# A change to a kernel

A Trainium2 kernel in raw Bass. Each change is traced through the code before it is run; then its result is given, and at the end why.

## The inputs

From the reference program:

~~~python
D_MODEL = 1024
BATCH = 1
SEQ = 512
DEPTH = 1
MIX_WIDTH = D_MODEL
CONV_WIDTH = MIX_WIDTH // 2
CONV_GROUPS = 8
CONV_K = 3
RET_WIDTH = MIX_WIDTH - CONV_WIDTH
RET_HEADS = 4
RET_HEAD_DIM = RET_WIDTH // RET_HEADS
RET_CHUNK = 128
ROPE_BASE = 10000.0
D_FF = 4 * D_MODEL
NORM_EPS = 1e-6
IN_COLS = 3 * CONV_WIDTH + 4 * RET_WIDTH
HEAD_DIM = 64
N_FOX_HEADS = 8
N_DSA_HEADS = 8
N_IDX_HEADS = 4
IDX_DIM = 64
TOPK_MAX = 256
Q_BLOCK = 128
N_BUCKETS = 32
MAX_DISTANCE = 128
D_FF_2 = 4 * D_MODEL
EPS = 1e-6
FOX_W = N_FOX_HEADS * HEAD_DIM
DSA_W = N_DSA_HEADS * HEAD_DIM
SPLIT_SIZES = [
    FOX_W, FOX_W, FOX_W,
    N_FOX_HEADS,
    DSA_W, DSA_W, DSA_W,
    N_IDX_HEADS * IDX_DIM,
    IDX_DIM,
    N_IDX_HEADS,
    D_MODEL, D_MODEL,
]
D_IN = int(sum(SPLIT_SIZES))
SPLIT_POINTS = [int(v) for v in np.cumsum(SPLIT_SIZES)[:-1]]
_drawn_inputs = setup_inputs
def setup_inputs(seed=0):
    out = dict(first_inputs(seed))
    for name, value in second_inputs(seed + 1).items():
        if name != "x":
            out[name + "_2"] = value
    return out
def setup_inputs(seed=0):
    import zlib
    import numpy as np
    out = dict(_drawn_inputs(seed))
    spreads = {}
    factors = {'ret_norm_g': 2.887,
     'g_norm1_2': 5.156,
     'b_forget_2': 7.234,
     'g_norm2_2': 3.928,
     'g_final_2': 2.906}
    for name, (base, spread) in spreads.items():
        noise = np.random.default_rng([zlib.crc32(name.encode()), seed]).standard_normal(out[name].shape)
        drawn = base * np.exp(spread * noise) if base else spread * noise
        out[name] = __import__('jax').numpy.asarray(drawn.astype(out[name].dtype))
    for name, factor in factors.items():
        out[name] = (out[name] * factor).astype(out[name].dtype)
    return out
~~~

## The kernel

This version passes the check below. Parts that the changes do not touch are left out, as marked.

~~~python
from contextlib import ExitStack
import concourse.bass as bass
import numpy as np
from concourse import mybir
F32 = mybir.dt.float32
F32R = mybir.dt.float32r
BF16 = mybir.dt.bfloat16
ALU = mybir.AluOpType
ACT = mybir.ActivationFunctionType
P = 128
T = 512
NT = T // P
D = 1024
KC = D // P
QW = D // 2
NQ = QW // P
DFF = 4 * D
NF = DFF // D
HEADS = 8
HD = 64
IDX_HEADS = 4
TOPK = min(256, T // 4)
EPS = 1e-6
SLOTS = 4
AHEAD = 2
BUCKETS = 32
NREL = T + P
MASKED = -3.0e38
TAKEN = -3.4e38
SA, SB, TR, OU = 4, 5, 6, 7
# ... lines 31 to 41 left out
VAT = {}
# ... lines 43 to 46 left out
NVEC = _n
# ... lines 48 to 52 left out
MLPS = ["mlp", "mlp2"]
# ... lines 54 to 56 left out
TAT = {}
_n = 0
for _name, _cols in TABS:
    TAT[_name] = _n
    _n += _cols
NTAB = _n
SMALL = TAT["onehot"]
# ... lines 64 to 94 left out
def wait(eng, sem, n):
    if not isinstance(n, int) or n > 0:
        eng.wait_ge(sem, n)
class Stage:
    def __init__(self, before, n, k, dmas=()):
# ... lines 100 to 105 left out
    def turn(self, s, i):
        return self.base[s] + i
    def landed(self, s, i):
        return self.raws[s] + 16 * self.dmas[s] * (i + 1)
def build(nc, tab, x, norm1_g, w_in, conv_w, conv_norm_g, ret_norm_g, w_out, norm2_g, w_up, w_down,
# ... lines 111 to 121 left out
    st_idx = Stage(st_mlp, 1, 3, [1, 1, 3])
# ... lines 123 to 135 left out
    with ctx:
        def sb(name, shape, dt=F32, where=ctx):
            return where.enter_context(nc.sbuf_tensor(name, shape, dt))
        sems = {}
        def sem(name):
            if name not in sems:
                sems[name] = ctx.enter_context(nc.semaphore(name))
            return sems[name]
# ... lines 144 to 154 left out
        small = sb("small", [P, SMALL])
        ident = small[:, TAT["ident"]:TAT["ident"] + P]
        group64 = small[:, TAT["group64"]:TAT["group64"] + P]
        identb, causalb = sb("identb", [P, P], BF16), sb("causalb", [P, P], BF16)
        ones = sb("ones", [P, P])
        epsc, spare = sb("epsc", [P, 1]), sb("spare", [P, 1])
        vec = sb("vec", [P, NVEC])
# ... lines 162 to 165 left out
        bfor = sb("bfor", [HEADS, 1])
        rowsum, rinv, mneg = sb("rowsum", [P, 8]), sb("rinv", [P, 8]), sb("mneg", [P, 8])
        wtok = sb("wtok", [P, NT * IDX_HEADS])
        top8 = sb("top8", [P, 8])
        odd = ExitStack()
        probt_odd = sb("probt_odd", [P, TURNED], where=odd)
        prob_evens = sb("prob_evens", [P, 2, KEYROW], where=odd)
        odd.close()
        nt = sb("nt", [P, 3, T])
        nsq = sb("nsq", [P, 2, T])
        nrs = sb("nrs", [P, T])
# ... lines 177 to 185 stand in the diff
        start.close()
        acc = sb("acc", [P, 6 * D], where=one)
        mix = ExitStack()
        rope = sb("rope", [P, 2, T], where=mix)
        cosr, sinr = rope[:, 0, :], rope[:, 1, :]
        ccs = sb("ccs", [P, T], where=mix)
# ... lines 192 to 199 stand in the diff
        osb, sg, silu = sb("osb", [P, T], where=mix), sb("sg", [P, T], where=mix), sb("silu", [P, T], where=mix)
        prod, ycv = sb("prod", [P, T + 2], where=mix), sb("ycv", [P, T], where=mix)
        r1 = sb("r1", [P, T], where=mix)
        r1sq = qf
# ... lines 204 to 209 stand in the diff
        vtoks = sb("vtoks", [P, 2, NT, QW], where=merge)
        q_up, q_dn = sb("q_up", [P, 4, T], F32R, where=merge), sb("q_dn", [P, 4, T], F32R, where=merge)
        merge.close()
        m_hi, m_lo = sb("m_hi", [P, KC, T], F32R, where=two), sb("m_lo", [P, KC, T], F32R, where=two)
        keys_done = ExitStack()
        gates = sb("gates", [P, 4, T], where=keys_done)
        keys_done.close()
# ... lines 217 to 224 left out
        index = ExitStack()
# ... lines 226 to 236 left out
        ps = ctx.enter_context(nc.psum_tensor("ps", [P, 8, T], F32))
# ... lines 238 to 241 left out
        bank_free = [sem(f"bank_free{s}") for s in range(SLOTS)]
# ... lines 243 to 248 left out
        def _(sp):
# ... lines 250 to 266 left out
            def brow_copy():
                sp.wait_ge(sem("brow_read"), 2)
                sp.dma_start(bias_rows[:, 0:1, :],
                             bass.AP(fbrow[:].tensor, fbrow[:].offset, [fbrow[:].ap[0], [0, 1], [1, NREL]])
                             ).then_inc(sem("brow_out"), 16)
            def brow_spread(j):
                if j == 0:
                    sp.wait_ge(sem("brow_out"), 16)
                h = 2 * j * P * NREL
                sp.dma_start(bass.AP(bias_rows.tensor, h + NREL, [[P * NREL, 2], [NREL, P - 1], [1, NREL]]),
                             bass.AP(bias_rows.tensor, h, [[P * NREL, 2], [0, P - 1], [1, NREL]])
                             ).then_inc(sem("brow_out"), 16)
# ... lines 279 to 288 left out
            for name, n in VECS[1:]:
# ... lines 290 to 294 left out
                else:
# ... lines 296 to 313 stand in the diff
            def ada_load(q, d, i, b):
                sp.wait_ge(sem(f"ada_used{b}"), q * 4 + 2 * d + i + 1)
# ... lines 316 to 329 stand in the diff
                        load(st_mlp, s, q * 4 + i, (whole, cols(w_up, q * D + i * 4 * P + s * P)))
                        if s == 0:
                            ada_load(q, 0, i, 1)
                        if s == 2:
                            ada_load(q, i, 1 - i, 0)
                for i in range(2):
                    for s in range(4):
                        src = w_down.rearrange("(q k p) n -> q p k n", q=NF, p=P)[
                            ds(q, 1), :, :, ds(i * 4 * P + s * P, P)].rearrange("q p k n -> p (q k) n")
                        load(st_mlp, s, q * 4 + 2 + i, (whole, src))
                        if s == 0:
# ... lines 341 to 349 stand in the diff
            load(st_idx, 1, 0, (whole, cols(w_in_2, W2_QI + P)))
            load(st_idx, 2, 0, (lambda d: d[:, :, 0:HD], cols(w_in_2, W2_KI, HD)),
                 (lambda d: d[:, :, HD:HD + HEADS], cols(w_in_2, W2_F, HEADS)),
                 (lambda d: d[:, :, HD + 32:HD + 32 + IDX_HEADS], cols(w_in_2, W2_WI, IDX_HEADS)))
# ... lines 354 to 360 left out
                load(st_att, 1, g, (whole, cols(w_in_2, at_k + g % NQ * P)))
# ... lines 362 to 367 stand in the diff
                else:
                    src = bass.AP(bias_rows.tensor, P - 1 + 2 * (p - NQ) * P * NREL,
# ... lines 370 to 379 stand in the diff
            sp.wait_ge(sem("ada_ready"), 3)
            sp.dma_start(gate_vec.rearrange("(m p) -> p m", p=P), ada[:, 5 * KC:6 * KC], allow_slow_non_contiguous=True
                         ).then_inc(sem("forget_out"), 16)
            for g in range(1, 2 * NQ):
# ... lines 384 to 389 stand in the diff
                else:
                    load(st_bra, 2, m, (lambda d: d[:, 0:NQ, :], cols(w_branch_fox_2, m * P)),
                         (lambda d: d[:, NQ:KC, :], cols(w_branch_dsa_2, m * P)))
            with sp.Fori(0, KC // 4) as i:
# ... lines 394 to 397 left out
            for dst, src in ((gate_row, gate_vec), (gfin_row, g_final_2)):
                sp.dma_start(dst[:], bass.AP(src.tensor, src.offset, [[0, P], [1, D]])).then_inc(sem("rows_in"), 16)
# ... lines 400 to 414 left out
            sp.dma_start(out[0, KEYROW:T, QW:D], otok[:, NT - 1, QW:D]).then_inc(sem("out"), 16)
            sp.wait_ge(sem("out"), 16 * (NT + 1))
        @block.gpsimd
        def _(pool):
            for s in range(1, SLOTS):
                pool.sem_inc(lo_ready[s], 1)
            pool.memset(ones[:], 1.0).then_inc(sem("const"), 1)
            pool.memset(epsc[:], EPS).then_inc(sem("const"), 1)
# ... lines 423 to 446 left out
        def _(pe):
            def unit(st, s, i, r_hi, r_lo, chunk_ready=None, part=(0, KC), cols=P, ks=range(KC), bank=None,
                     opens=True, closes=True):
                bank = s if bank is None else bank
                if opens:
                    pe.wait_ge(lo_ready[s], st.turn(s, i) + 1)
                    wait(pe, bank_free[s], st.turn(s, i))
# ... lines 454 to 462 left out
                if closes:
                    last.then_inc(used[s], 1)
            def square_sum(name, between=None):
                pe.wait_ge(sem("total"), sums_before(name) + KC)
                pe.matmul(ps[:, SA, :], ones[:], nt[:, 2, :], start=True, stop=False)
                if between:
                    between()
# ... lines 470 to 484 stand in the diff
                    last = pe.matmul(ps[:, TR, 2 * i:2 * i + 2], nsq[:, (KC - 1) % 2, i * P:(i + 1) * P], gones[:],
                                     start=False, stop=(i == NT - 1))
                last.then_inc(sem("norm_sum"), 1)
# ... lines 488 to 509 left out
            pe.transpose(ps[:, KC - 1, 0:KC], vrow[0:KC, :], ident[0:KC, 0:KC]).then_inc(sem("gain_turned"), 1)
            def turn_chunks(c):
                pe.wait_ge(sem(f"x_in{c}"), 16)
                for m in (2 * c, 2 * c + 1):
# ... lines 514 to 517 left out
                    for i in range(NT):
                        last = turn_in(i, m)
# ... lines 520 to 530 stand in the diff
                    t = slice(b * P, (b + 1) * P)
                    last = pe.matmul(ps[:, SA, t], kf[:, t], qf[:, t], start=True, stop=True)
                last.then_inc(sem("ret_s"), 1)
                for b in range(NT - 1):
                    last = pe.transpose(ps[:, SB, b * P:(b + 1) * P], kf[:, b * P:(b + 1) * P], ident)
# ... lines 536 to 608 left out
            unit(st_ret, 0, 0, u_hi, u_lo, part=(0, 2), closes=False)
            pe.wait_ge(sem("x_ready"), KC)
            pe.wait_ge(sem("roots_spread"), NT)
            for i in range(NT):
# ... lines 613 to 622 stand in the diff
                ret(j, j - 1)
            def conv_sum(p):
                pe.wait_ge(sem("csq_ready"), p + 1)
                pe.matmul(ps[:, SB, :], group64, nsq[:, 1, :], start=True, stop=True
# ... lines 627 to 676 left out
            def ada_rows(n, at, opens=True, closes=True):
                for g in range(4):
                    j = 4 * n + g
                    last = pe.matmul(ps[32 * g:32 * g + 32, SB, :], pick[:, 32 - at:64 - at], acc[:, j * QW:(j + 1) * QW],
                                     start=opens, stop=closes)
                if closes:
                    last.then_inc(sem("ada_sum"), 1)
            def ada_turned(half):
                pe.wait_ge(sem("arow_ready"), half + 1)
                for b in range(4):
                    last = pe.transpose(ps[:, (OU, SB)[half], b * P:(b + 1) * P], adaw[:, half, b * P:(b + 1) * P], ident)
# ... lines 688 to 690 left out
            ada_rows(0, 0)
            for s in range(4):
                unit(st_mlp, s, NF * 4 - 1, y_hi, y_lo)
# ... lines 694 to 703 stand in the diff
                for k in range(KC):
                    c = slice(k * P, (k + 1) * P)
                    pe.wait_ge(sem("norm_hi"), before("n3") + k + 1)
                    for s in range(2):
                        if k == 0:
                            pe.wait_ge(lo_ready[s], st.turn(s, 0) + 1)
                            wait(pe, bank_free[s], st.turn(s, 0))
                        pe.matmul(ps[:, s, q], w_hi[:, s, c], u_hi[:, k, q], start=(k == 0), stop=False)
                        pe.matmul(ps[:, s, q], w_lo[:, s, c], u_hi[:, k, q], start=False, stop=False)
                    if k == 0:
                        pe.wait_ge(hi_ready[2], st.turn(2, 0) + 1)
                        wait(pe, bank_free[2], st.turn(2, 0))
# ... lines 716 to 729 left out
            def two_units_early(st, i, name):
                for k in range(KC):
                    c = slice(k * P, (k + 1) * P)
                    pe.wait_ge(sem("norm_hi"), before(name) + k + 1)
                    for s in range(2):
                        if k == 0:
                            pe.wait_ge(lo_ready[s], st.turn(s, i) + 1)
                            wait(pe, bank_free[s], st.turn(s, i))
# ... lines 738 to 779 left out
            def t_step(p, n):
                i, hh = n // 2, n % 2
                pe.wait_ge(sem("att_prob"), 8 * p + n + 1)
                wait(pe, sem(f"probt_ready{hh}"), NT * p + i)
# ... lines 784 to 786 left out
            def pv(p, i):
                pe.wait_ge(sem("probt_ready0"), NT * p + i + 1)
                pe.wait_ge(sem("probt_ready1"), NT * p + i + 1)
                if i == 0:
                    wait(pe, sem("att_y"), p)
# ... lines 792 to 799 left out
            def pairs(st, s, i):
                def one(k0):
                    return lambda: unit(st, s, i, u_hi, u_lo, part=(k0, k0 + 2), opens=(k0 == 0), closes=(k0 + 2 == KC))
                return [one(k0) for k0 in range(0, KC, 2)]
            def value_slot(r, s, between=None):
# ... lines 805 to 815 left out
                if s < SLOTS - 1:
                    for kk in range(2):
# ... lines 818 to 823 stand in the diff
                        if between:
                            between()
                else:
                    for i in range(NT):
                        block(0, i)
                        block(1, i).then_inc((sem("values"), used[s])[i == NT - 1], 1)
                        if between and i == 1:
# ... lines 831 to 984 left out
        def _(act):
# ... lines 986 to 999 left out
            def square(name, m, x_sem, x0, n=None):
                n = m if n is None else n
                act.wait_ge(sem(x_sem), x0 + m + 1)
                wait(act, sem("total"), sums_before(name) + m)
                act.activation(nsq[:, n % 2:n % 2 + 1, :], xres[:, ds(m, 1), :], ACT.Square
                               ).then_inc(sem("norm_sq"), 1)
            def row_copy(n, bank, i, c):
                act.wait_ge(sem("x_turned"), KC + n + 1)
                act.activation(xrow[:, i, c * QW:(c + 1) * QW], ps[:, bank, :], ACT.Copy).then_inc(sem("xrow_ready"), 1)
            def ada_row_copy(half):
                act.wait_ge(sem("ada_sum"), 2 * half + 1)
                act.activation(adaw[:, half, 0:QW], ps[:, SB, :], ACT.Copy).then_inc(sem("arow_ready"), 1)
            def norm(name, shift):
                if name == "n3":
                    act.wait_ge(sem("both_sums"), 2)
                    act.activation(rinv[:, 0:NT], mneg[:, 0:NT], ACT.Sqrt).then_inc(sem("norm_root"), 1)
                    act.wait_ge(sem("both_sums"), 3)
                    act.activation(rinv[:, NT:2 * NT], mneg[:, NT:2 * NT], ACT.Sqrt).then_inc(sem("norm_root"), 1)
                    act.wait_ge(sem("both_sums"), 5)
# ... lines 1019 to 1022 left out
                else:
                    row_copy(0, SB, 0, 0)
                    act.wait_ge(sem("norm_sum"), NORMS.index(name))
                    act.activation(nrs[:], ps[:, SA, :], ACT.Sqrt, bias=epsc[:, 0:1], scale=1.0 / D
                                   ).then_inc(sem("norm_root"), 1)
                    for m in range(KC):
                        if m == 0:
                            row_copy(1, TR, 1, 0)
                        act.wait_ge(sem("norm_t"), KC * SHIFTED.index(name) + m + 1)
                        act.activation(u_hi[:, m, :], xg[:, m, :], ACT.Copy).then_inc(sem("norm_hi"), 1)
                        if 2 <= m <= 4:
                            row_copy(m, (OU, 2, 3)[m - 2], (2, 0, 1)[m - 2], (0, 1, 1)[m - 2])
                    return
                for m in range(KC):
                    act.wait_ge(sem("norm_t"), KC * SHIFTED.index(name) + m + 1)
                    act.activation(u_hi[:, m, :], nt[:, m % 3, :], ACT.Identity,
# ... lines 1039 to 1044 stand in the diff
            act.dma_start(vrow[0:KC, :], norm1_g.rearrange("(j p) -> j p", p=P)).then_inc(sem("gain_in"), 16)
            act.dma_start(small[:, P:SMALL], tab[:, P:SMALL]).then_inc(sem("small_in"), 16)
            act.wait_ge(sem("const"), 2)
            fetch_sqrt()
            def first_half(half):
                c = slice(half * QW, (half + 1) * QW)
                act.wait_ge(*((sem("w_first"), 16) if half == 0 else (raw_ready[0], 16)))
                act.activation(w_hi[:, 0, c], raw[:, 0, c], ACT.Copy).then_inc(hi_ready[0], 1)
            def value_evac(st, r, i0=0, i1=NT):
                for i in range(i0, i1):
# ... lines 1055 to 1058 left out
                    if st is st_rv:
                        act.activation(vtok[:, i, :], ps[:, i, :], ACT.Copy, scale=rootc[:, i:i + 1]).then_inc(bank_free[i], 1)
                    else:
                        act.activation(vtoks[:, r - 1, i, :], ps[:, i, :], ACT.Copy).then_inc(bank_free[i], 1)
            first_half(0)
            act.wait_ge(sem("gain_ready"), 1)
            for m in range(KC):
                act.wait_ge(sem("x_turned"), m + 1)
                act.activation(u_hi[:, m, :], ps[:, SA + m % 4, :], ACT.Copy,
                               scale=vec[:, VAT["norm1_g"] + m:VAT["norm1_g"] + m + 1]).then_inc(sem("norm_hi"), 1)
# ... lines 1069 to 1080 left out
            act.activation(rootc[:], rootc[:], ACT.Sqrt, bias=epsc[:, 0:1], scale=1.0 / D
# ... lines 1082 to 1084 left out
            value_evac(st_rv, 0, 0, 2)
            cast(st_ret, 2, 0)
# ... lines 1087 to 1097 stand in the diff
                act.activation(ktok[:], ps[:, SB, 0:KEYROW], ACT.Copy, scale=onward[:, ds(p, 1)]
                               ).then_inc(sem("ktok_ready"), 1)
# ... lines 1100 to 1109 left out
            def ret_hi(p):
                act.wait_ge(sem("ret_y"), p + 1)
                act.activation(y_hi[:, ds(NQ + p, 1), :], nt[:, 1:2, :], ACT.Copy).then_inc(sem("ret_hi"), 1)
            def sigmoid(j):
                act.wait_ge(sem("gate_in"), j + 1)
                wait(act, sem("silu_ready"), j)
# ... lines 1116 to 1160 left out
            for i in range(KC // 4):
                for s in range(4):
# ... lines 1163 to 1166 left out
                    act.wait_ge(sem("vec_ready"), 1)
                    act.activation(u_hi[:, ds(i * 4 + s, 1), :], xres[:, ds(i * 4 + s, 1), :], ACT.Copy,
                                   scale=vec[:, ds(VAT["norm2_g"] + i * 4 + s, 1)]).then_inc(sem("norm_hi"), 1)
# ... lines 1170 to 1264 left out
            def relu(n):
                i = n // IDX_HEADS + 1
                act.wait_ge(sem("idx_s"), n + 1)
                act.activation(ps[:, SA + n % 2, 0:(i + 1) * P], ps[:, SA + n % 2, 0:(i + 1) * P], ACT.Relu,
                               scale=HD ** -0.5).then_inc(sem("relu_ready"), 1)
# ... lines 1270 to 1287 left out
            def turned_last(p):
                act.wait_ge(sem("att_t"), 8 * p + 7)
                wait(act, sem("att_o"), NT * p)
                act.activation(turned(probt_even, NT - 1), ps[:, TURNS[0], :].rearrange("p (j t) -> p j t", t=P), ACT.Copy
                               ).then_inc(sem("probt_ready0"), 1)
            def turned_odd(p, i):
                keys = (i + 1) * P
                act.wait_ge(sem("att_t"), 8 * p + 2 * i + 2)
                wait(act, sem("att_o"), NT * (p - 1) + i + 1)
                act.activation(turned(probt_odd, i), ps[:, TURNS[1], 0:keys].rearrange("p (j t) -> p j t", t=P), ACT.Copy
                               ).then_inc(sem("probt_ready1"), 1)
            def y_evac(p):
                act.wait_ge(sem("att_o"), NT * (p + 1))
                act.activation(y_hi[:, ds(p, 1), :], ps[:, OU:OU + 1, :], ACT.Copy).then_inc(sem("att_hi"), 1)
# ... lines 1302 to 1318 left out
            act.dma_start(forget_rows, nt[0:HEADS, 1, :]).then_inc(sem("forget_out"), 16)
            ahead(st_val, 2, 1)
            ahead(st_val, 3, 1)
            value_evac(st_val, 2)
# ... lines 1323 to 1328 stand in the diff
            q_hi(1, False)
            exps(0, 1)
# ... lines 1331 to 1334 left out
            def gate_copy(s):
                act.wait_ge(used[s], st_bra.turn(s, 0) + 1)
                act.activation(gates[:, s, :], ps[:, s, :], ACT.Copy).then_inc(bank_free[s], 1)
# ... lines 1338 to 1340 left out
            def gate(s, m):
                act.wait_ge(used[s], st_bra.turn(s, m) + 1)
                wait(act, sem("merged"), m - 1)
# ... lines 1344 to 1346 left out
            def m_round(m):
                act.wait_ge(sem("merged"), m + 1)
                act.activation(m_hi[:, m, :], nt[:, 2, :], ACT.Copy).then_inc(sem("m_hi"), 1)
# ... lines 1350 to 1454 left out
        def _(dve):
# ... lines 1456 to 1471 left out
            def norm(name, gain, shift):
# ... lines 1473 to 1476 left out
                                      ).then_inc(sem("both_sums"), 1)
                    dve.wait_ge(sem("both_sums"), 1)
                    dve.scalar_tensor_tensor(mneg[:, 0:NT], g, 1.0 / D, mneg[:, 0:NT], ALU.mult, ALU.add
                                             ).then_inc(sem("both_sums"), 1)
                    dve.tensor_scalar(mneg[:, NT:2 * NT], f, 1.0 / D, EPS, ALU.mult, ALU.add
                                      ).then_inc(sem("both_sums"), 1)
# ... lines 1483 to 1485 left out
                        dve.reciprocal(rinv[:, c], rinv[:, c]).then_inc(sem("both_sums"), 1)
                        if half:
                            break
                        dve.wait_ge(sem("both_sums"), 4)
# ... lines 1490 to 1501 left out
                for m in range(KC):
# ... lines 1503 to 1507 left out
                    else:
                        if m == 0:
                            dve.wait_ge(sem("norm_root"), ROOTED.index(name) + 1)
                            dve.wait_ge(sem("gained"), KC)
                        dve.scalar_tensor_tensor(xg[:, m, :], nrs[:], ada[:, shift + m:shift + m + 1], xg[:, m, :],
                                                 ALU.mult, ALU.add).then_inc(sem("norm_t"), 1)
# ... lines 1514 to 1524 left out
            dve.tensor_copy(identb[:], ident).then_inc(sem("masks"), 1)
            dve.memset(prod[:, 0:2], 0.0).then_inc(sem("masks"), 1)
            dve.wait_ge(sem("gain_turned"), 1)
            dve.tensor_copy(vec[:, 0:KC], ps[:, KC - 1, 0:KC]).then_inc(sem("gain_ready"), 1)
# ... lines 1529 to 1537 left out
            dve.tensor_copy(causalb[:], small[:, TAT["causal"]:TAT["causal"] + P]).then_inc(sem("masks"), 1)
# ... lines 1539 to 1541 left out
            dve.wait_ge(sem("const"), 2)
            for i in range(NT):
# ... lines 1544 to 1550 stand in the diff
            dve.wait_ge(sem("vec_ready"), 1)
            def rotate(s, j, dst):
# ... lines 1553 to 1560 left out
                dve.tensor_tensor(dst[:], dst[:], nt[:, 2, :], ALU.add).then_inc(sem("rotated"), 1)
# ... lines 1562 to 1569 left out
            def ret_states(p):
                dve.wait_ge(sem("ret_o"), 2 * p + 1)
                dve.tensor_copy(state[:, 0, :], ps[:, TR, 0:P]).then_inc(sem("sdec_ready"), 1)
                for b in range(1, NT - 1):
                    dve.wait_ge(sem("sdec_ready"), NT * p + b + 1)
                    dve.scalar_tensor_tensor(state[:, b, :], state[:, b - 1, :], apart[:, ds(p, 1)],
                                             ps[:, TR, b * P:(b + 1) * P], ALU.mult, ALU.add).then_inc(sem("sdec_ready"), 1)
# ... lines 1577 to 1593 left out
            def gate_in(j):
                dve.wait_ge(used[2], st_ret.turn(2, j) + 1)
                wait(dve, sem("ret_y"), j)
# ... lines 1597 to 1618 left out
            def conv_in(j):
                dve.wait_ge(used[0], st_conv.turn(0, j) + 1)
                wait(dve, sem("prod_ready"), j)
# ... lines 1622 to 1628 stand in the diff
            def conv(j):
# ... lines 1630 to 1642 stand in the diff
                dve.tensor_tensor(ycv[:], ycv[:], r1[:], ALU.mult).then_inc(sem("ycv_done"), 1)
            def conv_norm(p):
# ... lines 1645 to 1647 left out
                dve.scalar_tensor_tensor(nt[:, 0, :], ycv[:], vec[:, ds(VAT["conv_norm_g"] + p, 1)], sg[:],
# ... lines 1649 to 1668 left out
            def add(st, n, s, i, m, scale, done):
                dve.wait_ge(used[s], st.turn(s, n) + 1)
                dve.wait_ge(bank_free[s], st.turn(s, n))
                dve.scalar_tensor_tensor(xres[:, ds(m, 1), :], ps[:, s:s + 1, :], scale, xres[:, ds(m, 1), :],
                                         ALU.mult, ALU.add).then_inc(sem(done), 1)
                dve.wait_ge(sem(done), i + 1)
                dve.sem_inc(bank_free[s], 1)
            def ada_piece(q, d, i, b):
# ... lines 1677 to 1683 left out
                else:
                    dve.scalar_tensor_tensor(a, adaw[:, b, :], c, a, ALU.mult, ALU.add).then_inc(sem("acc_done"), 1)
                dve.wait_ge(sem("acc_done"), 2 * n + b + 2)
                dve.sem_inc(sem(f"ada_used{b}"), 1)
            def wout(st, scale, done, next_norm, gained=False):
                clear_total(next_norm)
                for i in range(KC // 4):
                    for s in range(4):
# ... lines 1692 to 1697 left out
                                              ).then_inc(sem("gained"), 1)
                        if i * 4 + s < KC - 1:
# ... lines 1700 to 1706 stand in the diff
                gain, g_at = (gain1, VAT["g_norm1_2"]) if half == 0 else (gain2, VAT["g_norm2_2"])
                dve.wait_ge(sem("ada_sum"), 2 * half + 2)
                turned_ada = ps[:, (OU, SB)[half], :].rearrange("p (b g r) -> p g b r", b=4, g=4)
                for n in range(1 + half):
                    c = slice(a + 16 * n, a + 16 * (n + 1))
                    dve.tensor_tensor(ada[:, c].rearrange("p (g b) -> p g b", g=4), turned_ada[:, :, :, n],
                                      vec[:, VAT["b_ada_2"]:VAT["b_ada_2"] + 6 * KC][:, c].rearrange("p (g b) -> p g b", g=4),
                                      ALU.add).then_inc(sem("ada_ready"), 1)
                dve.wait_ge(sem("ada_ready"), 1 + 2 * half)
                at = KC + half * 3 * KC
                dve.scalar_tensor_tensor(gain[:], ada[:, at:at + KC], 1.0, vec[:, g_at:g_at + KC],
                                         ALU.add, ALU.mult).then_inc(sem("gains"), 1)
# ... lines 1719 to 1722 left out
            def mlp(st, name, next_norm, factor):
                def up_step(q, i, s):
                    if s == 0:
                        wait(dve, sem("mlp_x"), q * KC + mlp_before(name))
# ... lines 1727 to 1741 left out
                def down(q, i, last=False):
                    for s in range(4):
# ... lines 1744 to 1747 left out
                        wait(dve, sem("mlp_x"), n)
# ... lines 1749 to 1751 left out
                        dve.tensor_tensor(xres[:, ds(m, 1), :], nt[:, 0:1, :], xres[:, ds(m, 1), :], ALU.add
# ... lines 1753 to 1755 left out
                        if last and m == KC - 1:
                            modulation(0)
# ... lines 1758 to 1767 stand in the diff
                    up(q)
                    for i in range(2):
                        down(q, i)
                up(NF - 1)
# ... lines 1772 to 1774 left out
            def mlp_rows():
                st, name = st_mlp2, "mlp2"
                facts = rinv[:, 0:NT]
# ... lines 1778 to 1796 left out
                def down(q, r):
                    c = slice(r * QW, (r + 1) * QW)
                    dve.wait_ge(sem("mlp_x"), q * KC + (mlp_before(name) + r * NT))
                    for i in range(NT):
                        tile_done(q, r, i)
                        dve.scalar_tensor_tensor(gated[i], ps[:, i, :], facts[:, i:i + 1], gate_row[:, c], ALU.mult, ALU.mult
                                                 ).then_inc(bank_free[i], 1)
                    for i in range(NT):
                        dve.wait_ge(bank_free[i], st.turn(i, q * 4 + 2 + r) + 1)
                        dve.tensor_tensor(xrow[:, i, c], xrow[:, i, c], gated[i], ALU.add).then_inc(sem("mlp_x"), 1)
# ... lines 1807 to 1816 stand in the diff
                with dve.Fori(1, NF - 1) as q:
                    with dve.Fori(0, 2) as i:
# ... lines 1819 to 1821 left out
                q = NF - 1
                with dve.Fori(0, 2) as i:
                    up(q, i)
                for s in range(SLOTS):
                    dve.wait_ge(raw_ready[s], st.landed(s, NF * 4 - 1))
# ... lines 1827 to 1837 left out
                def second_half(i):
                    tile_done(q, 1, i)
                    dve.scalar_tensor_tensor(xrow[:, i, QW:D], ps[:, i, :], facts[:, i:i + 1], xrow[:, i, QW:D],
                                             ALU.mult, ALU.add).then_inc(sem("mlp_x"), 1)
                def invert(i):
                    dve.wait_ge(sem("norm_root"), ROOTED.index("n5") + i + 1)
                    dve.reciprocal(rootc[:, i:i + 1], rootc[:, i:i + 1]).then_inc(sem("norm_rinv"), 1)
                def finish(i):
                    dve.wait_ge(sem("norm_rinv"), INVERTED.index("n5") + i + 1)
                    dve.scalar_tensor_tensor(otok[:, i, QW:D], xrow[:, i, QW:D], rootc[:, i:i + 1], gfin_row[:, QW:D],
                                             ALU.mult, ALU.mult).then_inc(sem("otok0"), 1)
                def last_front():
                    dve.wait_ge(used[1], st.turn(1, NF * 4 - 1) + 1)
# ... lines 1851 to 1853 left out
                def last_quarter(h):
# ... lines 1855 to 1862 left out
                    dve.scalar_tensor_tensor(x, ps[:, SA + h, 0:QW // 2], facts[:, NT - 1:NT], x,
                                             ALU.mult, ALU.add).then_inc(sem("mlp_x"), 1)
# ... lines 1865 to 1875 left out
                dve.scalar_tensor_tensor(mneg[:, 2 * NT - 1:2 * NT], rowsum[:, 0:1], 1.0 / D, mneg[:, 2 * NT - 1:2 * NT],
                                         ALU.mult, ALU.add).then_inc(sem("row_mean"), 1)
# ... lines 1878 to 1880 left out
            dve.tensor_tensor(gsq[:], vec[:, VAT["final_norm_g"]:VAT["final_norm_g"] + KC],
                              vec[:, VAT["final_norm_g"]:VAT["final_norm_g"] + KC], ALU.mult).then_inc(sem("squares"), 1)
            dve.wait_ge(sem("squares"), 2)
            dve.tensor_copy(gones[:, 0:1], ones[:, 0:1]).then_inc(sem("squares"), 1)
# ... lines 1885 to 1891 left out
            def final_norm(m0, m1):
                for m in range(m0, m1):
# ... lines 1894 to 1900 stand in the diff
            dve.memset(q_dn[0:HD, 1:4:2, :].bitcast(F32), 0.0).then_inc(sem("q_ready"), 1)
# ... lines 1902 to 1910 stand in the diff
            dve.wait_ge(sem("wi_turned"), 1)
            for i in range(NT):
                last = dve.tensor_scalar(wtok[:, IDX_HEADS * i:IDX_HEADS * (i + 1)],
                                         ps[:, TR, i * 64 + 32:i * 64 + 32 + IDX_HEADS], IDX_HEADS ** -0.5, None, ALU.mult)
            last.then_inc(sem("wtok_ready"), 1)
            def forget_gates():
# ... lines 1917 to 1927 stand in the diff
            plan = selection_plan((2, 2, 2, 2, 21, 2, 1, 1, 0, 0, 0) + (0,) + (1,) * (4 * NQ - 1))
# ... lines 1929 to 1941 left out
            for n in range(IDX_HEADS * (NT - 1)):
# ... lines 1943 to 1949 left out
                if h == 0:
                    dve.tensor_scalar(wk, ps[:, SA + n % 2, 0:keys], w, 0.0, ALU.mult, ALU.add).then_inc(sem("idx_acc"), 1)
# ... lines 1952 to 1955 left out
                if h == IDX_HEADS - 1:
                    dve.wait_ge(sem("idx_acc"), n + 1)
                    d = work[:, i - 1, keys - P:keys]
                    dve.tensor_tensor(d, d, causalb[:], ALU.add).then_inc(sem("iscore"), 1)
                if n == 1:
                    forget_gates()
            def logits(p, n):
# ... lines 1963 to 1967 left out
                if p < NQ:
                    tab = tab2[:, 2 * (p % 2) + n % 2, 0:keys]
                else:
                    tab = tab2[:, 2 * (p % 2) + n % 2, T - keys:T]
# ... lines 1972 to 2090 left out
~~~

## The check

Each version is built for the chip and then run in the instruction-level simulator with its race detector on. The run must end, and the outputs must be finite and agree with the reference within bounds. A version can fail by a data race, a semaphore race, a deadlock, NaN or inf, wrong values, a read of memory that it has not written, or a refusal by the build. The simulator fills memory that was never written with NaN and refuses most reads of bytes that still belong to an earlier tile. The race detector takes semaphore waits and drains, with what follows from them, as order. Queue order serves between TensorE's matmuls and transposes, except in the row-tile case below; on another engine it does not order a compute instruction's write after an earlier compute instruction's read, whatever the distance. It also counts as data races, when nothing orders them, two engines on one PSUM bank and 32-partition quadrant, reads included; two matmuls from different row tiles of one tiling mode into one bank and quadrant; and two Pool instructions in which different Q7 cores both read or both write the same 16 partitions, the cores being counted from each operand's start partition. A wait on an engine's compute instruction covers its earlier compute instructions. Most reads of SBUF or PSUM bytes last written under another tensor's name are refused, padding included.

## Change 1, to the kernel above

~~~diff
--- before.py
+++ after.py
@@ -177,9 +177,6 @@
         one = ExitStack()
         fades = sb("fades", [P, P + 4 * NQ], where=one)
         keep, within, onward, apart, outward = [fades[:, 0:P]] + [fades[:, P + n * NQ:P + (n + 1) * NQ] for n in range(4)]
-        rows_made = ExitStack()
-        fbrow = sb("fbrow", [HEADS, NREL], where=rows_made)
-        rows_made.close()
         start = ExitStack()
         xtok = sb("xtok", [P, NT, D], where=start)
         vtok = sb("vtok", [P, NT, QW], where=start)
@@ -192,8 +189,6 @@
         qf, kf = sb("qf", [P, T], where=mix), sb("kf", [P, T], where=mix)
         pre = ExitStack()
         vrow = sb("vrow", [NVEC, P], where=pre)
-        oneh = sb("oneh", [BUCKETS, NREL], where=pre)
-        rbias = sb("rbias", [BUCKETS, HEADS], where=pre)
         pre.close()
         sdec = sb("sdec", [P, T], where=mix)
         ktok, state = sb("ktok", [P, KEYROW], where=mix), sb("state", [P, NT - 1, P], where=mix)
@@ -204,6 +199,9 @@
         mix.close()
         adaw = sb("adaw", [P, 2, 6 * D // 4], where=one)
         gones, pick = sb("gones", [P, 2], where=one), sb("pick", [P, 64], where=one)
+        fbrow = sb("fbrow", [HEADS, NREL], where=one)
+        oneh = sb("oneh", [BUCKETS, NREL], where=one)
+        rbias = sb("rbias", [BUCKETS, HEADS], where=one)
         one.close()
         two = ExitStack()
         merge = ExitStack()
@@ -296,18 +294,14 @@
                     src = src.rearrange("(j p) -> j p", p=P)
                 sp.dma_start(vrow[VAT[name]:VAT[name] + n, :], src
                               ).then_inc(sem("vrow_in"), 16)
-            sp.dma_start(oneh[:], tab[0:BUCKETS, TAT["onehot"]:TAT["onehot"] + NREL]).then_inc(sem("bias_in"), 16)
-            sp.dma_start(rbias[:], rel_bias_2).then_inc(sem("bias_in"), 16)
-            sp.dma_start(bfor[:], b_forget_2.rearrange("(h a) -> h a", a=1)).then_inc(sem("bfor_in"), 16)
+            sp.dma_start(bfor[:], b_forget_2.rearrange("(h a) -> h a", a=1)).then_inc(sem("rope_in"), 16)
             sp.dma_start(rope[:], tab[:, TAT["cos"]:TAT["cos"] + 2 * T].rearrange("p (a t) -> p a t", a=2)
                           ).then_inc(sem("rope_in"), 16)
             ret_loads(0)
             sp.dma_start(fades[:], tab[:, TAT["keep"]:TAT["keep"] + P + 4 * NQ]).then_inc(sem("decay_in"), 16)
             ret_loads(1)
-            brow_copy()
             with sp.Fori(2, NQ) as j:
                 ret_loads(j)
-            brow_spread(0)
             with sp.Fori(0, NQ) as j:
                 for s, at in enumerate([W1_CC, W1_CH, W1_CB]):
                     load(st_conv, s, j, (whole, cols(w_in, at + j * P)))
@@ -316,14 +310,15 @@
                 src = w_ada_2.rearrange("(q k p) n -> q k p n", q=NF, p=P)[
                     ds(q, 1), d, :, ds(i * 3 * D + b * 3 * D // 2, 3 * D // 2)]
                 sp.dma_start(adaw[:, b, :], src.rearrange("q p n -> p (q n)")).then_inc(sem(f"ada_in{b}"), 16)
-            brow_spread(1)
             for i in range(KC // 4):
                 for s in range(4):
                     load(st_out, s, i, (whole, cols(w_out, i * 4 * P + s * P)))
                     if i == 1 and s == 2:
                         sp.wait_ge(sem("mix_done"), 1)
                         ada_load(0, 0, 0, 0)
-            brow_spread(2)
+                        sp.dma_start(oneh[:], tab[0:BUCKETS, TAT["onehot"]:TAT["onehot"] + NREL]
+                                     ).then_inc(sem("bias_in"), 16)
+                        sp.dma_start(rbias[:], rel_bias_2).then_inc(sem("bias_in"), 16)
             def quarter(q, last=False):
                 for i in range(2):
                     for s in range(4):
@@ -341,9 +336,7 @@
                             ada_load(q, 1, i, 1)
                         if s == 2 and not (last and i == 1):
                             ada_load(q + i, 1 - i, 1 - i, 0)
-            quarter(0)
-            brow_spread(3)
-            with sp.Fori(1, NF - 1) as q:
+            with sp.Fori(0, NF - 1) as q:
                 quarter(q)
             quarter(NF - 1, True)
             load(st_idx, 0, 0, (whole, cols(w_in_2, W2_QI)))
@@ -362,6 +355,8 @@
             def tab_load(p):
                 if p >= 2:
                     sp.wait_ge(sem("att_logit"), 8 * (p - 1))
+                if p == NQ:
+                    sp.wait_ge(sem("brow_out"), 16 * (NQ + 1))
                 dst = tab2[:, 2 * (p % 2):2 * (p % 2) + 2, :]
                 if p < NQ:
                     src = bass.AP(forget_rows.tensor, 2 * p * T, [[0, P], [T, 2], [1, T]])
@@ -370,10 +365,10 @@
                                   [[NREL - 1, P], [P * NREL, 2], [1, T]])
                 sp.dma_start(dst, src).then_inc(sem("tab_in"), 16)
             value_loads(0, W2_FV)
+            brow_copy()
             value_loads(1, W2_DV)
             att_loads(0)
             sp.wait_ge(sem("ada_sum"), 4)
-            sp.wait_ge(sem("brow_out"), 16 * (NQ + 1))
             sp.wait_ge(sem("forget_out"), 16)
             tab_load(0)
             tab_load(1)
@@ -384,6 +379,9 @@
                 att_loads(g)
                 if g >= 2:
                     tab_load(g)
+                if g == 1:
+                    for j in range(NQ):
+                        brow_spread(j)
             for s, m in bra_order:
                 if s < 2:
                     load(st_bra, s, m, (whole, cols(w_in_2, (W2_GF, W2_GD)[s] + m * P)))
@@ -470,15 +468,14 @@
                 pe.wait_ge(sem("norm_sq"), sums_before(name) + KC)
                 pe.matmul(ps[:, SA, :], ones[:], nsq[:, (KC - 1) % 2, :], start=False, stop=True
                           ).then_inc(sem("norm_sum"), 1)
-            def both_sums():
+            def both_sums(between):
                 pe.wait_ge(sem("total_f"), KC)
                 pe.wait_ge(sem("total"), sums_before("n3") + KC)
                 for i in range(NT):
                     t = slice(i * P, (i + 1) * P)
                     pe.matmul(ps[:, TR, 2 * i:2 * i + 1], nt[:, 1, t], ones[:, 0:1], start=(i == 0), stop=False)
                     pe.matmul(ps[:, TR, 2 * i + 1:2 * i + 2], nt[:, 2, t], ones[:, 0:1], start=False, stop=False)
-                for _ in range(2):
-                    pe.matmul(ps[:, SB, 0:2 * P], ones[:], small[:, 0:2 * P], start=True, stop=True)
+                between()
                 pe.wait_ge(sem("norm_sq"), sums_before("n3") + KC)
                 pe.wait_ge(sem("squares"), 4)
                 for i in range(NT):
@@ -520,11 +517,13 @@
                     last.then_inc(sem("x_turned"), 1)
             def bias_rows_made():
                 pe.wait_ge(sem("bias_in"), 32)
-                pe.matmul(ps[0:HEADS, SB, :], rbias[:], oneh[:, 0:T], start=True, stop=True)
-                pe.matmul(ps[0:HEADS, OU, 0:P], rbias[:], oneh[:, T:NREL], start=True, stop=True
+                pe.wait_ge(bank_free[2], st_idx.turn(2, 0))
+                pe.matmul(ps[0:HEADS, 2, :], rbias[:], oneh[:, 0:T], start=True, stop=True)
+                pe.matmul(ps[0:HEADS, TR, 2 * P:3 * P], rbias[:], oneh[:, T:NREL], start=True, stop=True
                           ).then_inc(sem("brow_done"), 1)
+            def vectors_turned():
                 pe.wait_ge(sem("vrow_in"), 16 * (len(VECS) - 1))
-                pe.transpose(ps[:, OU, P:P + NVEC], vrow[:], ident[0:NVEC, 0:NVEC]).then_inc(sem("brow_done"), 1)
+                pe.transpose(ps[:, OU, 0:NVEC], vrow[:], ident[0:NVEC, 0:NVEC]).then_inc(sem("vec_turned"), 1)
             def ret_scores(p):
                 pe.wait_ge(sem("qk_ready"), 2 * p + 2)
                 for b in range(NT):
@@ -613,10 +612,9 @@
                 last = pe.transpose(ps[:, SA, i * P:(i + 1) * P], osb[:, i * P:(i + 1) * P], ident)
             last.then_inc(sem("gain_turned"), 1)
             unit(st_ret, 0, 0, u_hi, u_lo, part=(2, KC), opens=False)
-            bias_rows_made()
+            vectors_turned()
             unit(st_ret, 1, 0, u_hi, u_lo)
             unit(st_ret, 2, 0, u_hi, u_lo)
-            pe.wait_ge(sem("brow_read"), 2)
             pe.wait_ge(sem("vec_ready"), 1)
             ret_scores(0)
             with pe.Fori(1, NQ) as j:
@@ -694,10 +692,10 @@
                 if s == 1:
                     ada_turned(0)
             pe.wait_ge(sem("acc_done"), PIECES + 1)
-            both_sums()
-            ada_rows(1, 0, closes=False)
+            both_sums(lambda: ada_rows(1, 0, closes=False))
             ada_rows(2, 1, opens=False)
             roots_turned(0)
+            bias_rows_made()
             roots_turned(1)
             def idx_units():
                 st, q = st_idx, slice(P, T)
@@ -818,6 +816,8 @@
                         for i in range(NT):
                             if s == 0 and kk == 0:
                                 pe.wait_ge(bank_free[i], st_idx.turn(2, 0) if r == 0 and i == 2 else st_val.turn(i, r))
+                                if r == 0 and i == 2:
+                                    pe.wait_ge(sem("brow_read"), 1)
                             last = block(kk, i)
                         if kk == 1:
                             last.then_inc(used[s], 1)
@@ -1039,6 +1039,13 @@
                                    bias=ada[:, shift + m:shift + m + 1]).then_inc(sem("norm_hi"), 1)
                     if m == 2:
                         ada_row_copy(1)
+                    if m == 4:
+                        act.wait_ge(sem("brow_done"), 1)
+                        act.activation(fbrow[:, 0:T], ps[0:HEADS, 2, :], ACT.Copy, scale=HD ** 0.5
+                                       ).then_inc(sem("brow_read"), 1)
+                    if m == 6:
+                        act.activation(fbrow[:, T:NREL], ps[0:HEADS, TR, 2 * P:3 * P], ACT.Copy, scale=HD ** 0.5
+                                       ).then_inc(sem("brow_read"), 1)
             for s in range(1, SLOTS):
                 act.sem_inc(hi_ready[s], 1)
             act.dma_start(small[:, 0:P], tab[:, 0:P]).then_inc(sem("gain_in"), 16)
@@ -1087,11 +1094,8 @@
             value_evac(st_rv, 0, 2, NT)
             act.wait_ge(sem("gain_turned"), 2)
             act.activation(r1[:], ps[:, SA, :], ACT.Copy).then_inc(sem("r1_ready"), 1)
-            act.wait_ge(sem("brow_done"), 1)
-            act.activation(fbrow[:, 0:T], ps[0:HEADS, SB, :], ACT.Copy, scale=HD ** 0.5).then_inc(sem("brow_read"), 1)
-            act.wait_ge(sem("brow_done"), 2)
-            act.activation(fbrow[:, T:NREL], ps[0:HEADS, OU, 0:P], ACT.Copy, scale=HD ** 0.5).then_inc(sem("brow_read"), 1)
-            act.activation(vec[:, KC:NVEC], ps[:, OU, P + KC:P + NVEC], ACT.Copy).then_inc(sem("vec_ready"), 1)
+            act.wait_ge(sem("vec_turned"), 1)
+            act.activation(vec[:, KC:NVEC], ps[:, OU, KC:NVEC], ACT.Copy).then_inc(sem("vec_ready"), 1)
             def keys_turned(p):
                 act.wait_ge(sem("decay_in"), 16)
                 act.wait_ge(sem("ret_s"), 2 * p + 2)
@@ -1323,6 +1327,7 @@
             q_hi(0, False)
             q_hi(0, True)
             ahead(st_att, 0, 0)
+            act.wait_ge(sem("brow_out"), 16)
             k_hi(0)
             ahead(st_att, 1, 0)
             exps(0, 0)
@@ -1544,7 +1549,7 @@
                 dve.tensor_scalar(osb[:, i * P:(i + 1) * P], ones[:], rootc[:, i:i + 1], None, ALU.mult
                                   ).then_inc(sem("roots_spread"), 1)
             dve.wait_ge(sem("r1_ready"), 1)
-            dve.wait_ge(sem("rope_in"), 16)
+            dve.wait_ge(sem("rope_in"), 32)
             dve.tensor_tensor(cosr, cosr, r1[:], ALU.mult).then_inc(sem("rope_r"), 1)
             dve.tensor_tensor(sinr, sinr, r1[:], ALU.mult).then_inc(sem("rope_r"), 1)
             dve.wait_ge(sem("rope_r"), 2)
@@ -1622,7 +1627,7 @@
                 dve.tensor_tensor(ccs[:], ps[:, 0, :], r1sq[:], ALU.mult).then_inc(bank_free[0], 1)
                 dve.wait_ge(used[1], st_conv.turn(1, j) + 1)
                 dve.wait_ge(bank_free[0], st_conv.turn(0, j) + 1)
-                wait(dve, sem("conv_y3"), j)
+                wait(dve, sem("conv_taps"), 3 * j)
                 dve.tensor_tensor(prod[:, 2:T + 2], ps[:, 1, :], ccs[:], ALU.mult).then_inc(sem("prod_ready"), 1)
                 dve.wait_ge(sem("prod_ready"), j + 1)
                 dve.sem_inc(bank_free[1], 1)
@@ -1630,13 +1635,13 @@
                 taps = [vec[:, ds(VAT["conv_w"] + t * NQ + j, 1)] for t in range(3)]
                 wait(dve, sem("conv_t"), j)
                 dve.tensor_scalar(ycv[:], prod[:, 2:T + 2], taps[2], None, ALU.mult).then_inc(sem("conv_taps"), 1)
-                dve.wait_ge(sem("conv_taps"), 2 * j + 1)
+                dve.wait_ge(sem("conv_taps"), 3 * j + 1)
                 dve.scalar_tensor_tensor(ycv[:], prod[:, 1:T + 1], taps[1], ycv[:], ALU.mult, ALU.add
                                          ).then_inc(sem("conv_taps"), 1)
-                dve.wait_ge(sem("conv_taps"), 2 * j + 2)
+                dve.wait_ge(sem("conv_taps"), 3 * j + 2)
                 dve.scalar_tensor_tensor(ycv[:], prod[:, 0:T], taps[0], ycv[:], ALU.mult, ALU.add
-                                         ).then_inc(sem("conv_y3"), 1)
-                dve.wait_ge(sem("conv_y3"), j + 1)
+                                         ).then_inc(sem("conv_taps"), 1)
+                dve.wait_ge(sem("conv_taps"), 3 * j + 3)
                 dve.wait_ge(used[2], st_conv.turn(2, j) + 1)
                 dve.tensor_tensor(ycv[:], ps[:, 2, :], ycv[:], ALU.mult).then_inc(bank_free[2], 1)
                 dve.wait_ge(bank_free[2], st_conv.turn(2, j) + 1)
@@ -1700,7 +1705,6 @@
                             add_square(next_norm, i * 4 + s)
                         if gained and i == 1 and s % 2:
                             ada_piece(0, 0, 0, s // 2)
-            dve.wait_ge(sem("brow_out"), 16)
             wout(st_out, lambda m: 1.0, "x_mixed", "n2", gained=True)
             def modulation(half):
                 a = 16 * half
@@ -1758,10 +1762,10 @@
                 up(0)
                 dve.wait_ge(sem("norm_sum"), NORMS.index("n2"))
                 dve.tensor_scalar(factor[:], ps[:, SA, :], 1.0 / D, EPS, ALU.mult, ALU.add
-                                  ).then_inc(sem("mean_sq"), 1)
-                dve.wait_ge(sem("mean_sq"), MLPS.index(name) + 1)
+                                  ).then_inc(sem("factor"), 1)
+                dve.wait_ge(sem("factor"), 2 * MLPS.index(name) + 1)
                 dve.reciprocal(factor[:], factor[:]).then_inc(sem("factor"), 1)
-                dve.wait_ge(sem("factor"), MLPS.index(name) + 1)
+                dve.wait_ge(sem("factor"), 2 * MLPS.index(name) + 2)
                 for i in range(2):
                     down(0, i)
                 with dve.Fori(1, NF - 1) as q:
@@ -1807,10 +1811,10 @@
                 with dve.Fori(0, 2) as i:
                     up(0, i)
                 dve.wait_ge(sem("row_squares"), NT)
-                dve.tensor_scalar(facts, rowsum[:, 0:NT], 1.0 / D, EPS, ALU.mult, ALU.add).then_inc(sem("mean_sq"), 1)
-                dve.wait_ge(sem("mean_sq"), 2)
+                dve.tensor_scalar(facts, rowsum[:, 0:NT], 1.0 / D, EPS, ALU.mult, ALU.add).then_inc(sem("factor"), 1)
+                dve.wait_ge(sem("factor"), 3)
                 dve.reciprocal(facts, facts).then_inc(sem("factor"), 1)
-                dve.wait_ge(sem("factor"), 2)
+                dve.wait_ge(sem("factor"), 4)
                 dve.wait_ge(sem("rows_in"), 32)
                 for r in range(2):
                     down(0, r)
@@ -1894,7 +1898,7 @@
                     g = VAT["final_norm_g"] + m
                     dve.scalar_tensor_tensor(xres[:, m, :], xres[:, m, :], vec[:, g:g + 1], rfin[:],
                                              ALU.mult, ALU.mult).then_inc(sem("x_final"), 1)
-            dve.wait_ge(sem("bfor_in"), 16)
+            dve.wait_ge(sem("rope_in"), 32)
             dve.wait_ge(sem("masks"), 3)
             dve.tensor_copy(sel[:, 0, 0:P], causalb[:]).then_inc(sem("sel_ready"), 1)
             dve.memset(q_dn[HD:P, 0:4:2, :].bitcast(F32), 0.0)
@@ -1902,9 +1906,9 @@
             dve.wait_ge(sem("fw_ready"), 1)
             dve.wait_ge(sem("norm_u"), before("n3") + KC)
             f = fw[0:HEADS, :]
-            dve.tensor_scalar(nt[0:HEADS, 1, :], f, bfor[:, 0:1], None, ALU.add).then_inc(sem("fgate_z"), 1)
-            dve.tensor_scalar(nt[0:HEADS, 2, :], f, bfor[:, 0:1], 0.0, ALU.add, ALU.min).then_inc(sem("fgate_z"), 1)
-            dve.wait_ge(sem("fgate_z"), 2)
+            dve.tensor_scalar(nt[0:HEADS, 1, :], f, bfor[:, 0:1], None, ALU.add).then_inc(sem("fgate_log"), 1)
+            dve.tensor_scalar(nt[0:HEADS, 2, :], f, bfor[:, 0:1], 0.0, ALU.add, ALU.min).then_inc(sem("fgate_log"), 1)
+            dve.wait_ge(sem("fgate_log"), 2)
             dve.scalar_tensor_tensor(nt[0:HEADS, 1, :], nt[0:HEADS, 2, :], -2.0, nt[0:HEADS, 1, :],
                                      ALU.mult, ALU.add).then_inc(sem("fgate_abs"), 1)
             dve.memset(nrs[0:HEADS, :], 1.0).then_inc(sem("fgate_abs"), 1)
@@ -1917,11 +1921,11 @@
                 dve.wait_ge(sem("fgate_act"), 2)
                 dve.tensor_tensor(nt[0:HEADS, 2, :], nt[0:HEADS, 2, :], nt[0:HEADS, 1, :], ALU.subtract
                                   ).then_inc(sem("fgate_log"), 1)
-                dve.wait_ge(sem("fgate_log"), 1)
+                dve.wait_ge(sem("fgate_log"), 3)
                 dve.wait_ge(sem("fgate_abs"), 2)
                 dve.tensor_tensor_scan(nt[0:HEADS, 0, :], nrs[0:HEADS, :], nt[0:HEADS, 2, :], 0.0, ALU.mult, ALU.add
                                        ).then_inc(sem("fgate_log"), 1)
-                dve.wait_ge(sem("fgate_log"), 2)
+                dve.wait_ge(sem("fgate_log"), 4)
                 dve.tensor_scalar(nt[0:HEADS, 1, :], nt[0:HEADS, 0, :], -(HD ** 0.5), None, ALU.mult
                                   ).then_inc(sem("forget_ready"), 1)
             dve.wait_ge(sem("wtok_ready"), 1)
~~~

### Trace

1. Hunks, in order.
 - `fbrow` leaves `rows_made` and `oneh`/`rbias` leave `pre`. All three go to the end of `one`, after `adaw`, `gones`, `pick`.
 - SP: `bfor` now increments `rope_in`. The `oneh`/`rbias` loads move behind `mix_done`, `quarter(0)` joins the Fori, and `brow_copy` goes between the two `value_loads`. The spreads go after `att_loads(1)`, and the wait for 80 goes to `tab_load(NQ)`.
 - PE: `both_sums(between)` replaces two matmuls into SB by `ada_rows(1, 0)`. The bias matmuls go to bank 2 and TR columns 256:384, and `vectors_turned` uses OU 0:NVEC. Value bank 2 gains a `brow_read` wait.
 - ACT: `fbrow` copies at m == 4 and m == 6 of n3, vec copy on `vec_turned`, `brow_out` wait before `k_hi(0)`.
 - DVE: `rope_in` 32, `conv_taps` absorbs `conv_y3`, `factor` absorbs `mean_sq`, `fgate_log` absorbs `fgate_z`, and the `brow_out` wait before `wout` goes.

2. Addresses inside `one`, unpadded. `fades` takes 576 B. `acc` takes 24576, up to 25152. `adaw` takes 12288, up to 37440. `gones` and `pick` take 264, up to 37704. `fbrow` is 37704..40264, `oneh` 40264..42824, `rbias` up to 42856. Mix starts at 25152: rope to 29248, ccs to 31296, qf to 33344, kf to 35392, sdec to 37440, then `ktok`, `state` and more. The three tensors therefore lie over mix tensors, no longer over `xtok` or `acc`. The removed DVE wait on `brow_out` protected `acc` bytes, so its reason goes with the move.

3. Can the `oneh` DMA overwrite live mix data? It is issued in program order after `sp.wait_ge(sem("mix_done"), 1)`, the gate that `ada_load(0, 0, 0, 0)` uses for bytes over rope, ccs and qf. The increment of `mix_done` is in left-out lines. Whether it covers the last reads of the tensors beyond sdec cannot be read off. The last printed mix work is `conv_norm` on DVE, reading `ycv` and `sg`, and its semaphore name says the end of the mixer. Nothing printed contradicts it.

4. First reads under the new names. `oneh[:]` (32 x 640) and `rbias[:]` are filled whole, and PE waits for `bias_in` 32, the total of both. ACT writes `fbrow` in 0:T and T:NREL, all 640 columns, and `brow_copy` waits for `brow_read` 2. No unwritten byte is read.

5. Does another engine overwrite them too early in phase two? vtoks is 0..16384, q_up to 24576, q_dn to 32768, all below `fbrow`. `gates` is 32768..40960 and overlaps `fbrow`, but it is written in the branch phase, after `k_hi(0)`. The layout of lines 217 to 236 is left out. ACT now waits `brow_out` >= 16 before `k_hi(0)`, which protects `fbrow` from key writes and what follows. For `oneh`, PE reads it before `roots_turned(1)`. DVE's `modulation(1)` waits for `ada_sum` 4, which PE raises after the bias matmuls, and a wait on a PE instruction covers its earlier ones. A DVE write after that wait is thus behind the bias matmuls.

6. The TR bank. `both_sums` leaves sums in TR columns 0..7, read by DVE in the instructions raising `both_sums` to 1, 2 and 3. The reciprocal raises it to 4, and DVE waits for 4 before going on. `roots_turned(0)` needs inverted roots, hence lies behind those reads, and `bias_rows_made()` follows it. By the Trainium skill's PSUM page, start clears written-bits over the bank and quadrant, not data. The finished sums are no longer accumulated, so that is harmless. The output banks of `roots_turned` are in left-out lines.

7. TR afterwards: `wtok` reads columns up to 3*64+36 = 228 and the bias tail is at 256..383. Could PE's turn of the wi rows collide with ACT's read at m == 6? Those rows need the third idx unit, which needs all eight `norm_hi` chunks. The eighth comes from ACT at m == 7, after its m == 6 copy. Completion of m == 7 covers the copy. Closed.

8. Bank 2. PE waits `bank_free[2]` >= `st_idx.turn(2, 0)`, so the MLP sum has been read. ACT reads rows 0:8 after `brow_done` 1, which sits on the second matmul and covers the first. The next printed writer is value r == 0, i == 2. It waits only for `st_idx.turn(2, 0)`, not one more, so the idx unit of slot 2 evidently does not use bank 2. Its matmul is left out (716 to 729). The added `brow_read` 1 wait closes value against the read. ACT makes both increments in order, so 1 means the bank 2 copy.

9. Operands: K = 32, M = 8, N = 512 and 128, fp32 into one bank each. ACT reads PSUM and writes SBUF. The neighbours in bank 2 and TR are separated by semaphores, so row tiles do not matter.

10. `ada_rows(1, 0, closes=False)` inside `both_sums`. SB's former content was copied by `ada_row_copy(0)`, and `ada_turned(0)` waited `arow_ready` 1 before this. Acc is complete at `acc_done` PIECES + 1, waited before the call: piece k waits for k + 2, so the last gives PIECES + 1. The open TR group is another bank, so clears in SB leave it alone. `ada_rows(2, 1, opens=False)` then accumulates as before.

11. `vectors_turned`: output OU 0:NVEC, ACT copies KC:NVEC, the same offsets. Dropping `pe.wait_ge(sem("brow_read"), 2)` leaves `vec_ready` 1, which covers the only read of OU; SB is no longer written there.

12. Deadlock around n3? ACT at m == 4 waits for `brow_done`. PE needs `bias_in` (SP, long before), `bank_free[2]` (MLP done) and `roots_turned(0)` (DVE). None needs ACT past m = 4. SP's `brow_copy` waits for `brow_read` 2, from m == 6. What it delays, `value_loads(1)`, is not needed before n3 ends. ACT's `brow_out` wait is served by a DMA issued ahead of `value_loads(1)` and `att_loads(0)`. No cycle.

13. `brow_out`: the copy gives 16. SP waits for 16 before the first spread, so neither SP's nor ACT's wait for 16 can be met by a spread's partial increments. The four spreads reach 80 = 16*(NQ+1). They are issued at g == 1, and `tab_load(4)` waits for 80 before reading `bias_rows`. `tab_load` of 0 to 3 reads `forget_rows` only.

14. `rope_in`: two DMAs, both printed waits at 32, the total, so mixing their parts does no harm.

15. Merged counters. Conv j = 0: 1, 2, 3. j = 1: `conv_in` waits for 3, then 4, 5, 6. j = 3: waits for 9, ends at 12. Factor: 1, 2 for mlp, then 3, 4 for the rows. `fgate_log`: 1, 2 for the two z writes, the subtract waited at 3, the scan at 4. Each counter is raised by DVE alone in order. Waiters in left-out lines cannot be checked.

16. `quarter` in `Fori(0, NF - 1)`: q = 0 gives `ada_load` waits of 2d+i+1, with d = 0, i = 0 giving 1. q = 2 gives 9 and up. `last` is False for all three, as it was for `quarter(0)`. Turn and slice use q linearly.

17. Weighing: no printed line yields a fault. The riskiest new access is ACT's late read of TR 256:384 and bank 2 during n3. It is closed by the eight `norm_hi` waits for TR and by `brow_read` 1 for bank 2. The remaining risk is in the overlay beyond `adaw` and in the unseen banks of `roots_turned` and the idx unit. A failure there would most likely be a data race. The forecast is a pass.

Verdict before the run: it passes the check (chance of passing: 77 in 100).

### Result

The version passed the check. It also gave the right result on a Trainium2 chip.

## Why change 1 passed

A near version deadlocked:

~~~text
DeadlockException: Deadlock detected!
simulate(): machine quiescent with 43 timeline(s) still parked — deadlock:
  core 0 I-10991: parked on SemWait { wait: SyncWait { sync_type: semaphore, id: 109, ant_name: Some("lo_ready1"), wait_mode: sem_ge_reg, wait_value: None, wait_reg: Some("SP_tmp_191") }, receive_overhead_ns: 0 }
  core 0 I-1892: parked on SemWait { wait: SyncWait { sync_type: semaphore, id: 116, ant_name: Some("bank_free0"), wait_mode: sem_ge_imm, wait_value: Some(11), wait_reg: None }, receive_overhead_ns: 29 }
~~~

From that version to this one:

~~~diff
--- before.py
+++ after.py
@@ -1328,4 +1328,5 @@
             q_hi(0, True)
             ahead(st_att, 0, 0)
+            act.wait_ge(sem("brow_out"), 16)
             k_hi(0)
             ahead(st_att, 1, 0)
@@ -1705,5 +1706,4 @@
                         if gained and i == 1 and s % 2:
                             ada_piece(0, 0, 0, s // 2)
-            dve.wait_ge(sem("brow_out"), 16)
             wout(st_out, lambda m: 1.0, "x_mixed", "n2", gained=True)
             def modulation(half):
~~~

The easiest place to break was the order between the late `brow_copy()` and any engine waiting for it. SP now issues the copy after all quarters and `value_loads(0)`, and it first needs `brow_read` 2, which ACT raises at m == 4 and m == 6 of n3. A wait for `brow_out` is therefore safe only in work that n3 and those loads do not need.

The near version kept `dve.wait_ge(sem("brow_out"), 16)` before `wout(st_out, ...)`. DVE then stops before it evacuates the out projection, so the MLP, n3, both `fbrow` copies and the DMA never follow. The message shows a wait for `bank_free0` at 11, likely PE waiting for DVE to free bank 0, and a wait for `lo_ready1` in an SP register, likely a stalled load. It does not print the `brow_out` wait among its two lines.

That DVE wait guarded `acc`, which lay over the old `fbrow`; the new `fbrow` starts at 37704, above `acc`'s end at 25152. `act.wait_ge(sem("brow_out"), 16)` now stands before `k_hi(0)`, after n3's copies. The rule comes from the code: a wait must not precede work that its own increment depends on. Whether leaving out the ACT wait alone would race was not run.

The trace in hindsight. The forecast was right. Step 12 decided it: ACT's wait is served by a copy issued ahead of `value_loads(1)`, and both `brow_read` increments come earlier, in n3. Step 2 supplied why the DVE wait could go.

Step 2 is false where it says "The three tensors therefore lie over mix tensors, no longer over `xtok` or `acc`": only `fbrow` lay over those; `oneh` and `rbias` began after `vrow`, among mix tensors. Step 3 is false in naming `qf`: `ada_load(0, 0, 0, 0)` fills only `adaw[:, 0, :]`, bytes 25152..31296, which lie over `rope` and `ccs` and end where `qf` begins.

Steps 3, 5, 6, 7 and 8 rested partly on left-out lines: the `mix_done` increment, lines 217 to 236, the banks of `roots_turned`, the wi turn, and a guess that the third idx unit spares bank 2. The pass shows no fault there that the check detects.

To carry over. When a producer DMA is moved later in a queue, check each wait on its semaphore: the wait must come after all work the DMA's issue depends on, and a wait that guards the bytes the DMA reads must come before their first reuse.
